# A change to a kernel

A Trainium2 kernel in Tile. Each change is traced through the code before it is run; then its result is given, and at the end why.

## The inputs

From the reference program:

~~~python
D_MODEL = 1024
BATCH = 1
SEQ = 1024
DEPTH = 2
GRID_W = 64
CTX_LEN = 256
EPS = 1e-6
DN_HEADS = 4
DN_DK = 128
DN_DV = 128
DN_CHUNK = 64
DN_CONV_W = 3
QK_W = DN_HEADS * DN_DK
V_W = DN_HEADS * DN_DV
QKV_W = 2 * QK_W + V_W
POOL_WINDOWS = (2, 4, 8, 16)
POOL_GROUP = D_MODEL // 8
POOL_WIDTH = len(POOL_WINDOWS) * POOL_GROUP
MIX_WIDTH = V_W + POOL_WIDTH
EVEN_IN = QKV_W + V_W + 4 * DN_HEADS + POOL_WIDTH
SC_CONV_W = 3
N_EXPERTS = 16
D_EXPERT = D_MODEL // 2
EC_CAPACITY_FACTOR = 2
N_EVEN = (DEPTH + 1) // 2
N_ODD = DEPTH // 2
kernel_name = "hybrid_dit_deltanet_pool_shortconv_ecmoe"
_drawn_inputs = setup_inputs
def setup_inputs(seed: int = 0) -> dict:
    key = jax.random.key(seed)
    ks = jax.random.split(key, 24)
    f32 = jnp.float32
    D = D_MODEL
    nrm = lambda k, shape, s: jax.random.normal(k, shape, f32) * s
    dt = jnp.exp(jax.random.uniform(ks[10], (N_EVEN, 2, DN_HEADS), f32, math.log(1e-3), math.log(1e-1)))
    return {
        "x": nrm(ks[0], (BATCH, SEQ, D), 1.0),
        "c": nrm(ks[1], (BATCH, D), 1.0),
        "ctx": nrm(ks[2], (BATCH, CTX_LEN, D), 1.0),
        "c_ctx": nrm(ks[3], (D,), 1.0),
        "ada_w": nrm(ks[4], (DEPTH, D, 6 * D), 0.5 * D ** -0.5),
        "ada_b": nrm(ks[5], (DEPTH, 6 * D), 0.02),
        "norm_mix": 1.0 + nrm(ks[6], (DEPTH, D), 0.02),
        "norm_ffn": 1.0 + nrm(ks[7], (DEPTH, D), 0.02),
        "norm_final": 1.0 + nrm(ks[8], (D,), 0.02),
        "ev_w_in": nrm(ks[9], (N_EVEN, D, EVEN_IN), D ** -0.5),
        "dn_conv": nrm(ks[11], (N_EVEN, DN_CONV_W, QKV_W), DN_CONV_W ** -0.5),
        "dn_a_log": jnp.log(jax.random.uniform(ks[12], (N_EVEN, 2, DN_HEADS), f32, 1.0, 16.0)),
        "dn_dt_bias": dt + jnp.log(-jnp.expm1(-dt)),
        "dn_norm": 1.0 + nrm(ks[13], (N_EVEN, DN_DV), 0.02),
        "pool_w": nrm(ks[14], (N_EVEN, len(POOL_WINDOWS), POOL_GROUP, POOL_GROUP), POOL_GROUP ** -0.5),
        "pool_scale": 1.0 + nrm(ks[15], (N_EVEN, POOL_WIDTH), 0.1),
        "ev_w_out": nrm(ks[16], (N_EVEN, MIX_WIDTH, D), MIX_WIDTH ** -0.5),
        "sc_w_in": nrm(ks[17], (N_ODD, D, 3 * D), D ** -0.5),
        "sc_conv": nrm(ks[18], (N_ODD, SC_CONV_W, D), SC_CONV_W ** -0.5),
        "sc_w_out": nrm(ks[19], (N_ODD, D, D), D ** -0.5),
        "router": nrm(ks[20], (DEPTH, D, N_EXPERTS), D ** -0.5),
        "w_gate": nrm(ks[21], (DEPTH, N_EXPERTS, D, D_EXPERT), D ** -0.5),
        "w_up": nrm(ks[22], (DEPTH, N_EXPERTS, D, D_EXPERT), D ** -0.5),
        "w_down": nrm(ks[23], (DEPTH, N_EXPERTS, D_EXPERT, D), D_EXPERT ** -0.5),
    }
def setup_inputs(seed=0):
    import zlib
    import numpy as np
    out = dict(_drawn_inputs(seed))
    spreads = {}
    factors = {'ctx': 6.469,
     'c_ctx': 8.0,
     'norm_mix': 3.894,
     'norm_ffn': 6.113,
     'norm_final': 3.005,
     'dn_norm': 8.0}
    for name, (base, spread) in spreads.items():
        noise = np.random.default_rng([zlib.crc32(name.encode()), seed]).standard_normal(out[name].shape)
        drawn = base * np.exp(spread * noise) if base else spread * noise
        out[name] = __import__('jax').numpy.asarray(drawn.astype(out[name].dtype))
    for name, factor in factors.items():
        out[name] = (out[name] * factor).astype(out[name].dtype)
    return out
~~~

## The kernel

This version passes the check below. Parts that the changes do not touch are left out, as marked.

~~~python
import math
from contextlib import ExitStack
import concourse.bass as bass
import concourse.tile as tile
from concourse import bass_utils, mybir
from concourse.masks import make_identity
from concourse._compat import with_exitstack
F32 = mybir.dt.float32
F32R = mybir.dt.float32r
F16 = mybir.dt.float16
BF16 = mybir.dt.bfloat16
I32 = mybir.dt.int32
# ... lines 13 to 17 left out
P = 128
D = 1024
KD = D // P
SEQ = 1024
# ... lines 22 to 24 left out
DE = 512
CAP = 2 * SEQ // NE
EPS = 1e-6
ROW = D + NE
GRAN = 2048
class Cycle:
    def __init__(self, *pools):
        self.pools = [p for p, n in pools for _ in range(n)]
        self.at = 0
    def next(self):
        self.at += 1
        return self.pools[(self.at - 1) % len(self.pools)]
    def tile(self, *a, **k):
        return self.next().tile(*a, **k)
class Weights:
    def __init__(self, co, raw, pool, size=GRAN, pool_share=6):
        self.co, self.raw, self.pool, self.size, self.pool_share, self.n = co, raw, pool, size, pool_share, 0
    def fetch(self, src, shape):
        t = self.raw.tile([P, self.size], F32, tag="raw", name=self.co.name("raw"))[:, : math.prod(shape)]
        t = t.rearrange("p (a b) -> p a b", a=shape[0])
        self.co.nc.sync.dma_start(t, src)
        return t
    def split(self, raw, lo_engine=None):
        co, nc = self.co, self.co.nc
        pool = self.pool.next() if isinstance(self.pool, Cycle) else self.pool
        hi, lo = (
            pool.tile([P, self.size], F32R, tag=tag, name=co.name(tag))[:, : math.prod(raw.shape[1:])].rearrange(
                "p (a b) -> p a b", a=raw.shape[1]
            )
            for tag in ("whi", "wlo")
        )
        n = raw.shape[1] // 2
        for part in (slice(0, n), slice(n, 2 * n)):
            self.n += 1
            e = nc.gpsimd if self.pool_share and self.n % self.pool_share == 0 else nc.vector
            nc.scalar.copy(hi[:, part], raw[:, part])
            (lo_engine or e).tensor_sub(lo[:, part], raw[:, part], hi[:, part])
        return hi, lo
    def scaled(self, raw, scale):
        n = raw.shape[1]
        s = scale.rearrange("p (o n) -> p o n", o=1).to_broadcast([P, n, raw.shape[2]])
        self.co.nc.vector.tensor_tensor(raw, raw, s, op=ALU.mult)
        return raw
    def load(self, src, shape, lo_engine=None):
        return self.split(self.fetch(src, shape), lo_engine)
class Core:
    def __init__(self, ctx, tc):
        self.tc, self.nc = tc, tc.nc
        nc = self.nc
        self.const = ctx.enter_context(tc.tile_pool(name="const", bufs=1))
        self.dram = ctx.enter_context(tc.tile_pool(name="scratch", bufs=1, space=DRAM))
        self.n = 0
        self.ident = self.const.tile([P, P], F32, name="ident")
        make_identity(nc, self.ident)
        self.ones = self.const.tile([P, P], F32, name="ones")
        nc.vector.memset(self.ones, 1.0)
        self.mhalf = self.const.tile([P, NT], F32, name="mhalf")
        nc.gpsimd.memset(self.mhalf, -0.5)
        self.half = self.const.tile([P, 16], F32, name="half")
        nc.gpsimd.memset(self.half, 0.5)
    def name(self, s):
        self.n += 1
        return f"{s}{self.n}"
    def split(self, hi, lo, src):
        nc = self.nc
        nc.scalar.copy(hi, src)
        nc.vector.tensor_sub(lo, src, hi)
# ... lines 92 to 96 left out
    def broadcast(self, pool, row):
        t = pool.tile([P, row.shape[0]], F32, name=self.name("bc"))
        self.nc.sync.dma_start(t, row.rearrange("(o n) -> o n", o=1).to_broadcast([P, row.shape[0]]))
# ... lines 100 to 107 left out
def route_constants(co, c, tmp):
    nc = co.nc
    co.iota1 = c.tile([P, P], F16, name="iota1")
    nc.gpsimd.iota(co.iota1, pattern=[[1, P]], base=1, channel_multiplier=0, allow_small_or_imprecise_dtypes=True)
    co.tokid = c.tile([P, NT], F16, name="tokid")
    nc.gpsimd.iota(co.tokid, pattern=[[P, NT]], base=0, channel_multiplier=1, allow_small_or_imprecise_dtypes=True)
# ... lines 114 to 125 left out
    co.same = c.tile([P, P], BF16, name="same")
    nc.vector.tensor_scalar(co.same, qf, pf, None, op0=ALU.is_equal)
# ... lines 128 to 130 left out
    co.cand0 = c.tile([P, 1], I32, name="cand0")
    nc.vector.tensor_scalar(co.cand0, c1, float(2**27), None, op0=ALU.mult)
    co.cstep = c.tile([P, 10], F32, name="cstep")
    for r in range(10):
        step = 2.0 ** (27 - 3 * r)
        nc.vector.tensor_scalar(
            co.cstep[:, r : r + 1], c1, (step / 8 - step) if r < 9 else -1.0, None, op0=ALU.mult
        )
    co.tri16 = c.tile([P, P], BF16, name="tri16")
# ... lines 140 to 143 left out
    co.one16 = c.tile([P, P], BF16, name="one16")
    nc.vector.memset(co.one16, 1.0)
class Moe:
    def __init__(self, ctx, co, li, router, w_gate, w_up, w_down, mods, table, acc, out_pool, lay_pool, v_pool, ps):
        self.co, self.li, self.nc = co, li, co.nc
        self.ctx = ctx
        tc = co.tc
        self.w = (w_gate, w_up, w_down)
        self.table, self.acc, self.rp = table, acc, lay_pool
        row = lambda i: mods[i * D : (i + 1) * D]
        self.a2 = co.broadcast(out_pool, row(4))
        self.sh2 = co.broadcast(out_pool, row(3))
        self.g2 = co.broadcast(lay_pool, row(5))
        self.v = v_pool.tile([P, SEQ], F32, name=f"v{li}")
        self.columns(mods, router, out_pool, ps)
        self.aff = self.rp.tile([P, NT, NE], F32, name=f"aff{li}")
        self.stream, self.ahead = self.granules(), []
    def columns(self, mods, router, pool, ps):
        co, nc = self.co, self.nc
        rows = pool.tile([2 * KD, P], F32, name=co.name("mod_rows"))
        nc.sync.dma_start(rows, mods[3 * D : 5 * D].rearrange("(k p) -> k p", p=P))
# ... lines 165 to 168 left out
        cols = pool.tile([P, 2, KD, 1], F32, name=co.name("mod_cols"))
# ... lines 170 to 180 left out
        co, nc = self.co, self.nc
        if half == 0:
            self.logits = ps.tile([P, 512], F32, tag="y", name=co.name("lg"))
        pt = ps.tile([P, 512], F32, tag="tr", name=co.name("pt"))
# ... lines 185 to 191 left out
    def route_tile(self, t, x, pool, ps):
        co, nc, lg = self.co, self.nc, self.logits
# ... lines 194 to 210 left out
        nc.vector.scalar_tensor_tensor(h[:, :D], x, r, self.a2, op0=ALU.mult, op1=ALU.mult)
        nc.gpsimd.tensor_tensor(h[:, :D], h[:, :D], self.sh2, op=ALU.add)
        nc.scalar.copy(h[:, D:], e[:, 0, :])
        nc.sync.dma_start(self.table[t * P : (t + 1) * P, :], h)
    def select(self, pool, ps):
        co, nc, aff = self.co, self.nc, self.aff
# ... lines 217 to 222 left out
        for r in range(10):
            step = 2.0 ** (27 - 3 * r)
# ... lines 225 to 228 left out
            pn = ps.tile([P, 512], F32, tag="tr", name=co.name("pn"))
            nc.tensor.matmul(pn[:, :1], co.same, ok, start=True, stop=True)
            nc.vector.tensor_scalar(delta, pn[:, :1], step, co.cstep[:, r : r + 1], op0=ALU.mult, op1=ALU.add)
# ... lines 232 to 234 left out
        pth = ps.tile([P, 512], F32, tag="tr", name=co.name("pth"))
# ... lines 236 to 242 left out
        pp = ps.tile([P, 512], F32, tag="tr", name=co.name("pp"))
# ... lines 244 to 251 left out
        self.slot = self.rp.tile([P, NT, NE], F16, name=f"slot{self.li}")
# ... lines 253 to 255 left out
    def gather(self, e, pool, ps):
        co, nc = self.co, self.nc
# ... lines 258 to 264 left out
        pi = ps.tile([P, 512], F32, tag="tr", name=co.name("pi"))
# ... lines 266 to 274 left out
        nc.scalar.copy(aff, xg[:, D + e : D + e + 1])
        return idx, aff, xg
    def transposed(self, xg, pool, ps):
        co, nc = self.co, self.nc
        xh = pool.tile([P, KD, P], F32R, tag="xh", name=co.name("xh"), bufs=2)
        xl = pool.tile([P, KD, P], F32R, tag="xl", name=co.name("xl"), bufs=2)
        for half in range(2):
            pt = ps.tile([P, 512], F32, tag="tr", name=co.name("pt"))
# ... lines 283 to 286 left out
            sl = slice(4 * half, 4 * half + 4)
            co.split(xh[:, sl, :].rearrange("p k t -> p (k t)"), xl[:, sl, :].rearrange("p k t -> p (k t)"), pt)
# ... lines 289 to 297 left out
    def prefetch(self, weights, n, lo_engine=None):
        for _ in range(n):
            self.ahead.append(weights.load(next(self.stream), (4, 512), lo_engine))
    def weight(self, weights):
        if not self.ahead:
            self.prefetch(weights, 1)
        return self.ahead.pop(0)
    def experts(self, pool, weights, ps, raws, before_last, scatter_last):
        co, nc = self.co, self.nc
        rows = [self.gather(e, pool, ps) for e in range(2)]
        ahead = self.transposed(rows[0][2], pool, ps)
        self.prefetch(weights, 4, nc.gpsimd)
        for e in range(NE):
            (idx, aff, _), (xh, xl) = rows.pop(0), ahead
            if e + 2 < NE:
                rows.append(self.gather(e + 2, pool, ps))
            if rows:
                ahead = self.transposed(rows[0][2], pool, ps)
            acts = []
            for w in range(2):
                pa = ps.tile([P, 512], F32, tag="gu", name=co.name("gu"))
                for half in range(2):
                    g = self.weight(weights)
                    for k in range(4):
# ... lines 322 to 337 stand in the diff
                for k in range(4):
                    co.mm3(py, (hh[:, k, :], hl[:, k, :]), (g[0][:, k, :], g[1][:, k, :]), k == 0, k == 3)
                sl = slice(half * 512, (half + 1) * 512)
                nc.vector.scalar_tensor_tensor(
                    y[:, sl], py, aff, self.g2[:, sl], op0=ALU.mult, op1=ALU.mult
                )
            if e == NE - 1:
                xs = self.sums(idx, y, raws, pool, ps, before_last(pool))
                if not scatter_last:
                    return xs
# ... lines 348 to 354 left out
        return xs
    def sums(self, idx, y, raws, pool, ps, done):
        co, nc = self.co, self.nc
        xs = []
        for t in range(0, NT, 2):
            pair = raws.tile([P, 2, D], F32, tag="raw", name=co.name("raw"))
            for j in range(2):
                nc.sync.dma_start(pair[:, j, :], self.acc[(t + j) * P : (t + j + 1) * P, :])
                xs.append(pair[:, j, :])
# ... lines 364 to 368 left out
        place, lo, hi = wide("xh"), wide("xl"), wide("xh")
        nc.vector.tensor_scalar(place, tokens, number, None, op0=ALU.is_equal)
        for half in range(2):
            sl = slice(half * 512, (half + 1) * 512)
            co.split(hi[:, sl], lo[:, sl], y[:, sl])
        for t, x in enumerate(xs):
            for half in range(2):
                sl = slice(half * 512, (half + 1) * 512)
                p = ps.tile([P, 512], F32, tag="gu", name=co.name("plast"))
                nc.tensor.matmul(p, place[:, t * P : (t + 1) * P], hi[:, sl], start=True, stop=False)
                nc.tensor.matmul(p, place[:, t * P : (t + 1) * P], lo[:, sl], start=False, stop=True)
# ... lines 380 to 382 left out
        return xs
def loaded(co, src, pool, loads):
    x = pool.tile([P, D], F32, tag="nx", name=co.name("nx"), bufs=4)
    loads.append(co.nc.sync.dma_start(x, src).ins)
    return x
def transposed_norm(co, tile, n, pool, ps, put, pair_done=lambda pair: None):
    nc = co.nc
    for pair in range(n):
        xs = []
        for j in range(2):
            x = tile(2 * pair + j)
            junk = pool.tile([P, D], BF16, tag="njunk", name=co.name("nj"), bufs=1)
            r = co.rstd(pool, x, D, junk)
            nc.vector.tensor_scalar(x, x, r, None, op0=ALU.mult)
            xs.append(x)
        for k2 in range(KD // 2):
            pt = ps.tile([P, 512], F32, tag="tr", name=co.name("pt"))
            for q in range(2):
                for j in range(2):
                    nc.tensor.transpose(
                        pt[:, (2 * q + j) * P : (2 * q + j + 1) * P],
                        xs[j][:, (2 * k2 + q) * P : (2 * k2 + q + 1) * P],
                        co.ident,
                    )
            for q in range(2):
                put(pair, 2 * k2 + q, pt[:, 2 * q * P : 2 * (q + 1) * P])
        if pair:
            pair_done(pair - 1)
    pair_done(n - 1)
def modulated(co, pool, hi, lo, ps, a, sh, engine=None):
    nc = co.nc
    n = ps.shape[-1]
    full = pool.tile([P, 256], F32, tag="full", name=co.name("full"), bufs=3)[:, :n]
    nc.vector.tensor_scalar(full, ps, a, sh, op0=ALU.mult, op1=ALU.add)
    nc.scalar.activation(hi, ps, AF.Identity, bias=sh, scale=a)
    (engine or nc.vector).tensor_sub(lo, full, hi)
def out_weights(w_out, ks, nh):
    return w_out[ks * P : (ks + 4) * P, nh * 512 : (nh + 1) * 512].rearrange("(k p) n -> p k n", p=P)
def split_tile(co, pool, srcs):
    n = sum(src.shape[1] for src in srcs)
    hi, lo = (pool.tile([P, n, P], F32R, tag=tag, name=co.name(tag), bufs=2) for tag in ("mh", "ml"))
    k = 0
    for src in srcs:
        sl = slice(k, k + src.shape[1])
        co.split(hi[:, sl, :], lo[:, sl, :], src)
        k = sl.stop
    return [(hi[:, k, :], lo[:, k, :]) for k in range(n)]
def out_project(co, t, mix, ws, x_src, pool, ps, done, half_done=lambda t, x, nh: None, tag="gu"):
    nc = co.nc
    st = {}
    def begin():
        st["mix"] = mix()
        st["x"] = x = pool.tile([P, D], F32, tag="ox", name=co.name("ox"), bufs=3)
        nc.sync.dma_start(x, x_src[t * P : (t + 1) * P, :])
    def half(nh):
        x, m = st["x"], st["mix"]
        py = ps.tile([P, 512], F32, tag=tag, name=co.name("po"))
# ... lines 440 to 442 left out
        sl = slice(nh * 512, (nh + 1) * 512)
        nc.vector.tensor_tensor(x[:, sl], x[:, sl], py, op=ALU.add)
        half_done(t, x, nh)
    return [begin, lambda: half(0), lambda: half(1), lambda: done(t, st["x"])]
def conv3(co, out, u, wcol):
    nc = co.nc
    n = out.shape[-1]
    nc.vector.tensor_scalar(out, u[:, 1 : n + 1], wcol(1), None, op0=ALU.mult)
# ... lines 451 to 462 stand in the diff
    hT = pool.tile([P, 2, KD, SEQ], F32R, name="h1T")
    def put(pair, k, pt):
        sl = slice(pair * 256, (pair + 1) * 256)
        modulated(co, norm_pool, hT[:, 0, k, sl], hT[:, 1, k, sl], pt, a[:, k : k + 1], sh[:, k : k + 1], nc.gpsimd)
    transposed_norm(co, lambda t: xs[t], NT // 2, norm_pool, ps, put)
    def project(g, j, half):
        p = ps.tile([P, 512], F32, tag="gu", name=co.name("pin"))
        for k in range(KD):
            ws = slice(j * P, (j + 1) * P)
            hs = slice(half * 512, (half + 1) * 512)
# ... lines 473 to 479 stand in the diff
        c2 = (
            last_pool.tile([P, 2, SEQ], F32, tag="raw", name=co.name("raw"))
            if last else pool.tile([P, 2, SEQ], F32, tag="cv", name=co.name("cv"))
        )
        us = [pool.tile([P, SEQ + 2], F32, tag="u", name=co.name("u"), bufs=2) for j in range(2)]
        for half in range(2):
            sl = slice(half * 512, (half + 1) * 512)
            for j in range(2):
                nc.scalar.copy(gc[:, j, sl], project(gs[0], j, half))
            for j in range(2):
                nc.vector.tensor_tensor(
                    us[j][:, 1 + half * 512 : 1 + (half + 1) * 512], gc[:, j, sl], project(gs[1], j, half), op=ALU.mult
                )
        for j, u in enumerate(us):
            nc.gpsimd.memset(u[:, 0:1], 0.0)
            nc.gpsimd.memset(u[:, SEQ + 1 : SEQ + 2], 0.0)
            conv3(co, c2[:, j, :], u, lambda tap: wcol(tap, 2 * pair + j))
        order = [(half, j) for half in range(2) for j in range(2)]
        for half, j in order if last else sorted(order, key=lambda o: o[1]):
            sl = slice(half * 512, (half + 1) * 512)
            nc.vector.tensor_tensor(c2[:, j, sl], c2[:, j, sl], project(gs[2], j, half), op=ALU.mult)
            if half and not last:
                nc.sync.dma_start(mixT[2 * pair + j], c2[:, j, :])
    return c2
H = 4
NL = NT
NC = NL + CTX // P
# ... lines 507 to 517 left out
def small_columns(co, rows, pool, ps):
    nc = co.nc
    total = sum(ap.shape[0] for _, ap in rows)
# ... lines 521 to 523 left out
    at, where = 0, {}
    for name, ap in rows:
        n = ap.shape[0]
# ... lines 527 to 529 left out
    p = ps.tile([P, 512], F32, tag="tr", name=co.name("prow"))
    nc.tensor.transpose(p[:, :P], t, co.ident)
    cols = co.const.tile([P, total], F32, name=co.name("cols"))
    nc.vector.tensor_copy(cols, p[:, :total])
    return {name: cols[:, a : a + n] for name, (a, n) in where.items()}
def ada_first(co, cs, ada_w0, cols, pool, raws, ps):
    nc = co.nc
    pa = ps.tile([P, 512], F32, tag="tr", name="ada_first")
    for k in range(KD):
        raw = raws.tile([P, KD * 264], F32, tag="raw", name=co.name("raw"))[:, : 2 * D]
        nc.sync.dma_start(raw, ada_w0[k * P : (k + 1) * P, : 2 * D])
        for j in range(4):
            nc.tensor.matmul(
                pa[32 * j : 32 * j + 32, :], cs[:, k, :], raw[:, j * 512 : (j + 1) * 512], start=k == 0, stop=k == KD - 1,
# ... lines 544 to 547 left out
    pt = ps.tile([P, 512], F32, tag="tr", name="ada_cols")
# ... lines 549 to 554 left out
    for s in range(2):
        nc.vector.tensor_tensor(grid(sh[:, :, s]), v[:, 0:2, :, s], grid(cols["ada_b"][:, 0:KD]), op=ALU.add)
        nc.vector.tensor_tensor(grid(a[:, :, s]), v[:, 2:4, :, s], grid(cols["ada_b"][:, KD : 2 * KD]), op=ALU.add)
        nc.vector.scalar_tensor_tensor(a[:, :, s], a[:, :, s], 1.0, cols["norm_mix0"], op0=ALU.add, op1=ALU.mult)
    return a, sh
def ada_blocks(co, cs, ada_w, ada_b, b, norm, mods, pool, raws, ps, tag, parts=1):
    nc = co.nc
    c0, w = b * 2 * D, 2 * D // parts
    st = {}
    def products(k):
        if k == 0:
# ... lines 566 to 568 left out
            nc.sync.dma_start(st["rows"][0:P:32, :], ada_b[c0 : c0 + 2 * D].rearrange("(j n) -> j n", j=4))
        for h in range(parts):
            raw = raws.tile([P, w], F32, tag="raw", name=co.name("raw"))
            nc.sync.dma_start(raw, ada_w[k * P : (k + 1) * P, c0 + h * w : c0 + (h + 1) * w])
            for j in range(w // 512):
                q = 32 * (h * w // 512 + j)
                nc.tensor.matmul(
                    st["p"][q : q + 32, :], cs[:, k, :], raw[:, j * 512 : (j + 1) * 512], start=k == 0, stop=k == KD - 1,
                    tile_position=(0, q),
                )
    def end():
        rows = st["rows"]
        if b == 2:
            st["norm"] = raws.tile([P, w], F32, tag="raw", name=co.name("raw"))[:, :512]
# ... lines 583 to 587 left out
        nc.sync.dma_start(mods[c0 : c0 + 2 * D].rearrange("(j n) -> j n", j=4), rows[0:P:32, :])
# ... lines 589 to 594 left out
    co.maskf = c.tile([P, P], F32, name="maskf")
    co.maskb = c.tile([P, P], F32, name="maskb")
    co.trif = c.tile([P, P], F32, name="trif")
    co.trib = c.tile([P, P], F32, name="trib")
# ... lines 599 to 622 left out
        p = ps.tile([P, 512], F32, tag="tr", name=co.name("pcnt"))
# ... lines 624 to 629 left out
class Mixer0:
    def __init__(self, co, aps, cols, hT):
        self.co, self.nc, self.aps, self.cols, self.hT = co, co.nc, aps, cols, hT
        d, c = co.dram, co.const
        self.d_q = d.tile([H, P, SEQ], F32, name="d_q")
        self.d_kT = d.tile([H, P, TOK], F32, name="d_kT")
        self.d_k = d.tile([H, P, NC, P], F32, name="d_k")
        self.d_v = d.tile([H, P, NC, P], F32, name="d_v")
        self.d_A = d.tile([H, P, 2, NL, P], F32, name="d_A")
        self.d_Y = d.tile([H, P, 2, NC, P], F32, name="d_Y")
        self.d_z = d.tile([H, P, SEQ], F32, name="d_z")
        self.mixT = d.tile([KD, P, SEQ], F32, name="d_mixT")
        self.gT = d.tile([H * NI, P], F32, name="d_gT")
        self.blk = d.tile([H, NI, 4, 1024], F32, name="d_blk")
        self.inv = d.tile([H, 2, 2, NC, 4, 1024], F32, name="d_inv")
        self.gates = c.tile([P, NC, 16], F32, name="gates")
        names = ("beta", "G", "eg", "neg", "ed", "cd", "bp", "bed")
        self.beta, self.G, self.eg, self.neg, self.ed, self.cd, self.bp, self.bed = (
            c.tile([P, H, 2, NC], F32, name=f"g_{n}") for n in names
        )
        self.rq = c.tile([P, H, NL], F32, name="g_rq")
    def w_in(self, c0, n):
        return self.aps["ev_w_in"][0][:, c0 : c0 + n].rearrange("(k p) n -> p k n", p=P)
    def by_token(self, pool, a, sh, gs, band, ps):
        co, nc, aps = self.co, self.nc, self.aps
# ... lines 655 to 671 left out
                    p = ps.tile([P, 512], F32, tag="gu", name=co.name("pg"))
# ... lines 673 to 680 left out
                    p = ps.tile([P, 512], F32, tag="gu", name=co.name("pp"))
# ... lines 682 to 707 left out
    def gating(self, pool, ps):
        co, nc, aps = self.co, self.nc, self.aps
        new = lambda s: pool.tile([P, H, 2, NC], F32, name=s)
# ... lines 711 to 726 left out
        p = ps.tile([P, 512], F32, tag="tr", name=co.name("pgs"))
# ... lines 728 to 730 left out
        pt = ps.tile([P, 512], F32, tag="tr", name=co.name("pgt"))
# ... lines 732 to 738 left out
        pr = ps.tile([P, 512], F32, tag="tr", name=co.name("pgr"))
# ... lines 740 to 743 left out
    def fetch(self, weights, c0):
        return weights.fetch(self.w_in(c0, P), (KD, P))
    def project(self, h, s, gs, cv, pool, ps):
        co, nc, hT = self.co, self.nc, self.hT
        t0, n = SPANS[s]
        whats = (0, 1, 2) if s < 2 else (1, 2)
        tap = lambda w, j: self.cols["dn_conv"][:, j * 12 + w * 4 + h : j * 12 + w * 4 + h + 1]
# ... lines 751 to 753 left out
                banks[w] = ps.tile([P, 512], F32, tag="gu", name=co.name("pq"))
# ... lines 755 to 760 left out
        def convolve(w):
# ... lines 762 to 774 left out
            if s == 1:
                first, last = cv[w][0], cv[w].pop(1)
# ... lines 777 to 789 left out
        co, nc, hT = self.co, self.nc, self.hT
# ... lines 791 to 793 left out
                banks[t0] = ps.tile([P, 512], F32, tag="gu", name=co.name("pz"))
# ... lines 795 to 810 left out
        co, nc = self.co, self.nc
# ... lines 812 to 831 left out
        co, nc = self.co, self.nc
# ... lines 833 to 899 left out
    def base(self, h, pool, engine):
        co, nc = self.co, self.nc
        R = 104
        flat = lambda t: t.rearrange("p r c -> p (r c)")
        st = {}
        def begin():
            new = lambda s: pool.tile([P, 32, 32], F32, tag=f"base{s}", name=co.name("base"))
# ... lines 907 to 918 left out
        def column(j):
            M, X = st["M"], st["X"]
            shape = [R, 31 - j, j + 1]
# ... lines 922 to 943 left out
    def invert(self, h, L, Ys, pool, ps):
        co, nc = self.co, self.nc
        st = {}
        at = lambda c: (L[c // 4], c % 4)
        def load():
            st["W"] = W = pool.tile([P, 2, 2, NC, 64], F32, tag="W", name=co.name("W"))
            nc.gpsimd.memset(W, 0.0)
            for b in range(4):
                sl = slice(32 * (b % 2), 32 * (b % 2) + 32)
                nc.sync.dma_start(
                    W[32 * b : 32 * b + 32, :, :, :, sl].rearrange("p w d c j -> p (w d c) j"),
                    self.inv[h].rearrange("w d c b (i j) -> b i (w d c) j", i=32)[b],
                )
        def halves(q, d):
            lo, hi = slice(q, q + 32), slice(q + 32, q + 64)
# ... lines 959 to 967 left out
        def first(c0, n):
# ... lines 969 to 981 left out
                st[w] = ps.tile([P, 512], F32, tag="tr", name=co.name("pinv"))
# ... lines 983 to 1027 left out
        nc, co = self.nc, self.co
# ... lines 1029 to 1046 left out
    def scan(self, heads, sets, outputs, pool, ps, loading=lambda: None):
        co, nc = self.co, self.nc
# ... lines 1049 to 1058 left out
        S = {}
        def step(s, i, d):
# ... lines 1061 to 1087 left out
            if s < NC - 1:
                new = pool.tile([P, P], F32, tag=f"S{i}{d}", name=co.name("S"), bufs=2)
                if old is None:
                    nc.vector.tensor_copy(new, p[:, 2, :])
                else:
                    nc.vector.scalar_tensor_tensor(new, old, col(self.cd), p[:, 2, :], op0=ALU.mult, op1=ALU.add)
                S[i, d] = new
# ... lines 1095 to 1103 left out
        for s in range(NC):
            steps += [lambda s=s, i=i, d=d: step(s, i, d) for i in range(len(heads)) for d in range(2)]
# ... lines 1106 to 1109 left out
    def head_output(self, h, O, outputs, pool, ps):
        co, nc = self.co, self.nc
        zs = outputs.tile([P, SEQ], F32, tag="zs", name=co.name("zs"), bufs=2)
        nc.sync.dma_start(zs, self.d_z[h])
        def chunks(cs):
# ... lines 1115 to 1128 left out
            for i, c in enumerate(cs):
                sl = slice(c * P, (c + 1) * P)
                nc.vector.scalar_tensor_tensor(
                    zs[:, sl], p[:, i * P : (i + 1) * P], self.cols["dn_norm"], zs[:, sl], op0=ALU.mult, op1=ALU.mult
                )
        return zs, chunks
class Psum:
    def __init__(self, ctx, tc, side=None, **bufs):
        self.pools = {}
        self.add(ctx, tc, side, **bufs)
    def add(self, ctx, tc, side=None, **bufs):
        for t, n in bufs.items():
            self.pools[t] = ctx.enter_context(
                tc.tile_pool(name=f"ps_{t}", bufs=n, space=PSUM, side=side, reuse_waits="tile")
            )
    def tile(self, shape, dt, tag, **k):
        return self.pools[tag].tile(shape, dt, tag=tag, **k)
@with_exitstack
def hybrid_dit_kernel(stack, tc, aps):
    nc = tc.nc
    out = aps["out"]
    co = Core(stack, tc)
    delta_constants(co)
    mods = [co.dram.tile([6 * D], F32, name=f"mods{i}") for i in range(2)]
    tables = [co.dram.tile([SEQ, ROW], F32, name=f"table{i}") for i in range(2)]
    accs = [co.dram.tile([SEQ, D], F32, name=f"acc{i}") for i in range(2)]
    part = co.dram.tile([SEQ, D], F32, name="part")
    mix1 = co.dram.tile([KD - 2, P, SEQ], F32, name="d_mix1")
    kp = lambda ap: ap.rearrange("(k p) -> k p", p=P)
    def urgent(steps, offset=1000):
        def early(step):
            with tc.high_priority(offset):
                step()
        return [lambda step=step: early(step) for step in steps]
    pooled = lambda name, bufs=1, side="left": tc.tile_pool(name=name, bufs=bufs, side=side, reuse_waits="tile")
    with ExitStack() as sa:
        ps = Psum(sa, tc, side="right", tr=2, pa=2)
        sg = ExitStack()
        ps.add(sg, tc, side="left", gu=3, ad=1)
        rows = [
            ("c", kp(aps["c"][0])),
            ("c_ctx", kp(aps["c_ctx"])),
            ("ada_b", kp(aps["ada_b"][0][0 : 2 * D])),
            ("norm_mix0", kp(aps["norm_mix"][0])),
            ("dn_conv", aps["dn_conv"][0].rearrange("t (k p) -> (t k) p", p=P)),
            ("pool_scale", kp(aps["pool_scale"][0])),
            ("dn_norm", aps["dn_norm"]),
            ("norm_mix1", kp(aps["norm_mix"][1])),
            ("sc_conv", aps["sc_conv"][0].rearrange("t (k p) -> (t k) p", p=P)),
        ]
        right = ExitStack()
        hT = right.enter_context(pooled("ht", side="right")).tile([P, 2, KD, TOK], F32R, name="hT")
        mx = Mixer0(co, aps, None, hT)
        cs = co.const.tile([P, KD, 32], F32, name="cs")
        nc.vector.memset(cs, 0.0)
        with ExitStack() as left:
            wz = left.enter_context(pooled("wz", 2))
            pj = left.enter_context(pooled("pj"))
            with ExitStack() as sr:
                raws = sr.enter_context(pooled("rawz", 3, "right"))
                with pooled("start") as st:
                    cols = mx.cols = small_columns(co, rows, st, ps)
                    nc.scalar.activation(cs[:, :, 0], cols["c"], AF.Silu)
                    nc.scalar.activation(cs[:, :, 1], cols["c_ctx"], AF.Silu)
                    band = band_matrices(co, pj, ps)
                    a, sh = ada_first(co, cs, aps["ada_w"][0], cols, st, raws, ps)
                nc.vector.memset(cs[:, :, 1], 0.0)
                weights = Weights(co, raws, wz, KD * 264, pool_share=2)
                gs = [weights.load(mx.w_in(c0, 264), (KD, 264)) for c0 in (G0, G0 + 264)]
            ada_steps = lambda li, b, *a: ada_blocks(
                co, cs, aps["ada_w"][li], aps["ada_b"][li], b, aps["norm_ffn"][li], mods[li], *a
            )
            loads = mx.by_token(pj, a, sh, gs, band, ps)
            proj = right.enter_context(pooled("proj", side="right"))
            weights = Weights(co, right.enter_context(pooled("wraw", 3, "right")), right.enter_context(pooled("wq", 3, "right")), KD * P, pool_share=0)
            fetch = lambda h: [
                mx.fetch(weights, c0)
                for c0 in ([w * 512 + h * P for w in range(3)] if h < H else [Z0 + h * P for h in range(H - 1)])
            ]
            with tc.issue_after(loads[5]):
                gs = {0: [weights.split(raw) for raw in fetch(0)]}
            mx.gating(pj, ps)
        left = ExitStack()
        heads = left.enter_context(pooled("heads"))
        raws = left.enter_context(pooled("adaraw", 2))
        ada = [[]] + [ada_steps(0, b, proj, raws, ps, "ad", 2) for b in (1, 2)]
        cv = {h: [[], [], []] for h in range(H)}
        E = {h: [] for h in range(H)}
        project = lambda h, s: mx.project(h, s, gs[h], cv[h], proj, ps)
# ... lines 1218 to 1221 left out
        ahead = fetch(1)
        weave(project(0, 1), mx.decays(0, E[0], heads))
        base = []
        for h in range(H):
            gs[h + 1] = [weights.split(ahead.pop(0))]
            weave(project(h, 2), front(h, 0), base[-3:])
            gs[h + 1] += [weights.split(raw) for raw in ahead]
            before = invert(h - 1) if h else []
            base = front(h, 2) + urgent(mx.base(h, heads, nc.vector if h >= H - 2 else nc.gpsimd), 300)
            if h + 1 < H:
                weave(project(h + 1, 0), front(h, 1), before[:8], ada[h][:4])
                ahead = fetch(h + 2)
# ... lines 1234 to 1236 left out
        z = lambda h: mx.project_z(h, gs[H], heads, ps)
        last = mx.fetch(weights, Z0 + 3 * P)
        n = len(base) - 33
        weave(z(0)[:5], urgent(front(H - 1, 1) + base[:n]))
        weave(z(0)[5:] + [lambda: gs[H].append(weights.split(last))] + z(1) + z(2) + z(3), urgent(base[n:]), before)
        right.close()
        sg.close()
        ps.add(sa, tc, side="left", sc=4)
        route = stack.enter_context(pooled("route", side="right"))
        with ExitStack() as right:
            pool = right.enter_context(pooled("scan0", side="right"))
            route_constants(co, route, pool)
            sets = right.enter_context(pooled("sets0", side="right"))
            zs, steps = mx.scan((0, 1), sets, pool, pool, ps)
            n = len(steps) // 2
            weave(steps[:n], urgent(invert(H - 1)))
            weave(steps[n:])
            for h in range(2):
                nc.sync.dma_start(mx.mixT[h], zs[h])
        left.close()
        wpa = stack.enter_context(pooled("wpa", 2, "right"))
        raws = stack.enter_context(pooled("raw", 4, "right"))
        weights = Weights(co, raws, wpa)
        mix0 = ExitStack()
        outputs = mix0.enter_context(pooled("mix", side="right"))
        out_pool = mix0.enter_context(pooled("pass", side="right"))
        with ExitStack() as s:
            sets = s.enter_context(pooled("sets1"))
            scan1 = s.enter_context(pooled("scan1"))
            w_out = aps["ev_w_out"][0]
            raw_out = []
            zs23, steps = mx.scan(
                (2, 3), sets, outputs, scan1, ps,
                lambda: raw_out.extend(weights.fetch(out_weights(w_out, 4, nh), (4, 512)) for nh in range(2)),
# ... lines 1271 to 1273 left out
            g1 = co.broadcast(outputs, mods[0][2 * D : 3 * D])
            ws = [[weights.split(weights.scaled(raw, g1[:, nh * 512 : (nh + 1) * 512]))] for nh, raw in enumerate(raw_out)]
            def pooled_mix(t):
                m = out_pool.tile([P, 4, P], F32, tag="mt", name=co.name("mt"))
                nc.sync.dma_start(m, mx.mixT[4:, :, t * P : (t + 1) * P].rearrange("k p t -> p k t"))
                return split_tile(co, out_pool, [m])
            keep = lambda t, x: nc.sync.dma_start(part[t * P : (t + 1) * P, :], x)
            pass1 = [
                step
                for t in range(NT)
                for step in out_project(co, t, lambda t=t: pooled_mix(t), ws, aps["x"][0], out_pool, ps, keep, tag="tr")
# ... lines 1285 to 1294 stand in the diff
            with pooled("out") as pool:
                make = lambda: Moe(
# ... lines 1297 to 1313 stand in the diff
        ]
        moe = make()
        order = (3, 4, 2, 5, 1, 6, 0, 7)
        for t in order:
            ts = slice(t * P, (t + 1) * P)
            srcs = [zs01[:, :, ts]] + [z[:, ts].rearrange("p (o t) -> p o t", o=1) for z in zs23]
            for step in out_project(
                co, t, lambda: split_tile(co, out_pool, srcs), ws, part, out_pool, ps,
                lambda t, x: moe.route_tile(t, x, pool, ps), lambda t, x, nh: moe.route_half(t, x, nh, pool, ps),
# ... lines 1323 to 1334 stand in the diff
            ts = slice(t * P, (t + 1) * P)
            m = pool.tile([P, KD - 2, P], F32, tag="mt", name=co.name("mt"), bufs=2)
            nc.sync.dma_start(m, mix1[:, :, ts].rearrange("k p t -> p k t"))
            return split_tile(co, pool, [m, mix1_last[:, :, ts]])
        for t in range(NT):
            steps = out_project(
                co, t, lambda t=t: mix(t), ws, accs[0], pool, ps, lambda t, x: moe[0].route_tile(t, x, pool, ps),
                lambda t, x, nh: moe[0].route_half(t, x, nh, pool, ps),
            )
            tiles.append(steps)
        tiles[0].pop(0)()
        tiles[1].pop(0)()
        moe.append(make())
        for steps in tiles:
            for step in steps:
                step()
        return moe[0]
    def other0(pool, ps):
        with pooled("ada1") as rows:
# ... lines 1354 to 1363 stand in the diff
        t = small.tile([2 * KD, P], F32, name="mod1_rows")
        nc.sync.dma_start(t, mods[1][0 : 2 * D].rearrange("(k p) -> k p", p=P))
        p = ps.tile([P, 512], F32, tag="tr", name="pmod1")
        nc.tensor.transpose(p[:, : 2 * KD], t, co.ident[: 2 * KD, : 2 * KD])
        sh1 = small.tile([P, KD], F32, name="sh1")
        a1 = small.tile([P, KD], F32, name="a1")
        nc.vector.tensor_copy(sh1, p[:, :KD])
        nc.vector.scalar_tensor_tensor(a1, p[:, KD : 2 * KD], 1.0, cols["norm_mix1"], op0=ALU.add, op1=ALU.mult)
# ... lines 1372 to 1381 stand in the diff
                weights.scaled(weights.fetch(out_weights(aps["sc_w_out"][0], ks, nh), (4, 512)), g1[:, nh * 512 : (nh + 1) * 512])
                for ks in (0, 4)
            ]
            for nh in range(2)
        ]
    def final_norm(pool):
        nf = pool.tile([P, ROW], F32, tag="xg", name="norm_final", bufs=2)[:, :D]
        nc.sync.dma_start(nf, aps["norm_final"].rearrange("(o n) -> o n", o=1).to_broadcast([P, D]))
        def done(t, x):
            r = co.rstd(pool, x, D, pool.tile([P, D], F16, tag="oh", name=co.name("junk"), bufs=2))
# ... lines 1392 to 1398 stand in the diff
    "w_up", "w_down",
]
_OUTS = [((1, SEQ, D), "float32")]
def kernel(**inputs):
    import numpy as _np
    import concourse.bacc as _bacc
    import concourse.tile as _tile
# ... lines 1406 to 1409 left out
    for name in _INS:
        a = _np.ascontiguousarray(inputs[name])
        arrays[f"in_{name}_dram"] = a
        args[name] = nc.dram_tensor(f"in_{name}_dram", a.shape, _mybir.dt.from_np(a.dtype), kind="ExternalInput").ap()
    for i, (shape, dtype) in enumerate(_OUTS):
        dt = _mybir.dt.from_np(_np.dtype(dtype))
        args["out"] = nc.dram_tensor(f"out_{i}_dram", shape, dt, kind="ExternalOutput").ap()
# ... lines 1417 to 1420 left out
~~~

## The check

Each version is built for the chip and then run in the instruction-level simulator with its race detector on. The run must end, and the outputs must be finite and agree with the reference within bounds. A version can fail by a data race, a semaphore race, a deadlock, NaN or inf, wrong values, a read of memory that it has not written, or a refusal by the build. The simulator fills memory that was never written with NaN and refuses most reads of bytes that still belong to an earlier tile. Tile gives a tile its slot at its first write; tiles of one tag take their slots in the order in which the code first writes them, while other ready work may be reordered; a deadlock over slots is found when the kernel is built.

## Change 1, to the kernel above

~~~diff
--- before.py
+++ after.py
@@ -322,16 +322,16 @@
                         kk = 4 * half + k
                         co.mm3(pa, (xh[:, kk, :], xl[:, kk, :]), (g[0][:, k, :], g[1][:, k, :]), kk == 0, kk == KD - 1)
                 acts.append(pa)
-            sg = pool.tile([P, DE], F32, tag="sg", name=co.name("sg"), bufs=2)
+            sg = pool.tile([P, DE], F32, tag="sg", name=co.name("sg"), bufs=1)
             nc.scalar.activation(sg, acts[0], AF.Silu)
             nc.vector.tensor_tensor(sg, sg, acts[1], op=ALU.mult)
             pt = ps.tile([P, 512], F32, tag="tr", name=co.name("pt"))
             for k in range(4):
                 nc.tensor.transpose(pt[:, k * P : (k + 1) * P], sg[:, k * P : (k + 1) * P], co.ident)
-            hh = pool.tile([P, 4, P], F32R, tag="hh", name=co.name("hh"), bufs=2)
-            hl = pool.tile([P, 4, P], F32R, tag="hl", name=co.name("hl"), bufs=2)
+            hh = pool.tile([P, 4, P], F32R, tag="hh", name=co.name("hh"), bufs=1)
+            hl = pool.tile([P, 4, P], F32R, tag="hl", name=co.name("hl"), bufs=1)
             co.split(hh.rearrange("p k t -> p (k t)"), hl.rearrange("p k t -> p (k t)"), pt)
-            y = pool.tile([P, D], F32, tag="y", name=co.name("y"), bufs=2)
+            y = pool.tile([P, D], F32, tag="y", name=co.name("y"), bufs=1)
             for half in range(2):
                 g = self.weight(weights)
                 py = ps.tile([P, 512], F32, tag="y", name=co.name("py"))
@@ -451,12 +451,8 @@
     nc.vector.scalar_tensor_tensor(out, u[:, 0:n], wcol(0), out, op0=ALU.mult, op1=ALU.add)
     nc.vector.scalar_tensor_tensor(out, u[:, 2 : n + 2], wcol(2), out, op0=ALU.mult, op1=ALU.add)
 def short_conv_weights(weights, w_in, pair):
-    return [
-        weights.load(
-            w_in[:, s * D + pair * 256 : s * D + (pair + 1) * 256].rearrange("(k p) n -> p k n", p=P), (KD, 256)
-        )
-        for s in (1, 2, 0)
-    ]
+    cols = lambda s: slice(s * D + pair * 256, s * D + (pair + 1) * 256)
+    return [weights.fetch(w_in[:, cols(s)].rearrange("(k p) n -> p k n", p=P), (KD, 256)) for s in (1, 2, 0)]
 def short_conv_in(ctx, co, xs, a, sh, wcol, w_in, mixT, weights, first, norm_pool, last_pool, ps, other):
     nc, tc = co.nc, co.tc
     pool = ctx.enter_context(tc.tile_pool(name="sc", bufs=1))
@@ -473,7 +469,7 @@
             co.mm3(p, (g[0][:, k, ws], g[1][:, k, ws]), (hT[:, 0, k, hs], hT[:, 1, k, hs]), k == 0, k == KD - 1)
         return p
     for pair in range(KD // 2):
-        gs = short_conv_weights(weights, w_in, pair) if pair else first
+        gs = [weights.split(raw) for raw in short_conv_weights(weights, w_in, pair)] if pair else first
         other(pair)
         gc = pool.tile([P, 2, SEQ], F32, tag="gc", name=co.name("gc"), bufs=1)
         last = pair == KD // 2 - 1
@@ -1285,10 +1281,10 @@
             ]
             for step in steps + pass1:
                 step()
-    def feed_forward(li, start, buffers, other=lambda pool, ps: None, before_last=None):
+    def feed_forward(li, start, other=lambda pool, ps: None, before_last=None):
         with ExitStack() as s:
             ps = Psum(s, tc, tr=2, gu=4, y=2)
-            wpb = s.enter_context(pooled("wpb", buffers[0]))
+            splits = [*kept_splits, (s.enter_context(pooled("wpb", 2 - li)), 2 - li)]
             lay = s.enter_context(pooled("lay"))
             sv = ExitStack()
             v = sv.enter_context(pooled("v"))
@@ -1297,17 +1293,17 @@
                     s, co, li, aps["router"][li], aps["w_gate"][li], aps["w_up"][li], aps["w_down"][li], mods[li],
                     tables[li], accs[li], pool, lay, v, ps,
                 )
-                moe = start(make, wpb, pool, ps)
-            wpx = s.enter_context(pooled("wpx", buffers[1], "right"))
+                moe = start(make, splits, pool, ps)
+            raws_on = s.enter_context(pooled("raw_on", 5, "right"))
             with pooled("beside", 4) as pool, pooled("sel") as sel:
                 moe.select(sel, ps)
                 other(pool, ps)
             sv.close()
             pool = s.enter_context(pooled("exp"))
-            weights = Weights(co, shared[1], Cycle((wpa, 2), shared[0], (wpx, buffers[1]), (wpb, buffers[0])))
-            return moe.experts(pool, weights, ps, shared[1], before_last, li == 0)
-    def start0(make, wpb, pool, ps):
-        weights = Weights(co, raws, wpb)
+            weights = Weights(co, Cycle(*kept_raws, (raws_on, 5)), Cycle(*splits))
+            return moe.experts(pool, weights, ps, mixed_raws(), before_last, li == 0)
+    def start0(make, splits, pool, ps):
+        weights = Weights(co, raws, splits[-1][0])
         ws = [
             [weights.split(weights.scaled(weights.fetch(out_weights(w_out, 0, nh), (4, 512)), g1[:, nh * 512 : (nh + 1) * 512]))]
             for nh in range(2)
@@ -1323,12 +1319,10 @@
             ):
                 step()
         mix0.close()
-        shared.append((stack.enter_context(pooled("wps", 1, "right")), 1))
-        more = stack.enter_context(pooled("more", 2, "right"))
-        shared.append(Cycle((raws, 4), (more, 2)))
+        kept_raws.append((stack.enter_context(pooled("more", 2, "right")), 2))
         return moe
-    def start1(make, wpb, pool, ps):
-        weights = Weights(co, shared[1], Cycle((wpa, 2), shared[0], (wpb, 1)))
+    def start1(make, splits, pool, ps):
+        weights = Weights(co, mixed_raws(), Cycle(*splits))
         ws = [[weights.split(raw) for raw in half] for half in raw_out1]
         moe, tiles = [], []
         def mix(t):
@@ -1354,10 +1348,16 @@
             for step in ada_steps(1, 0, rows, pool, ps, "gu"):
                 step()
     def before_last(pool):
-        weights = Weights(co, shared[1], Cycle((wpa, 2), shared[0]))
-        first.append((weights, short_conv_weights(weights, aps["sc_w_in"][0], 0)))
-    shared, first = [], []
-    xs = feed_forward(0, start0, (2, 1), other0, before_last)
+        raw = short_conv_weights(Weights(co, mixed_raws(), None), aps["sc_w_in"][0], 0)
+        split = Weights(co, None, wpa).split
+        first.extend([split(raw[0]), split(raw[1]), raw[2]])
+    kept_splits, kept_raws, kept_cycle, first = [(wpa, 2)], [(raws, 4)], [], []
+    def mixed_raws():
+        if not kept_cycle:
+            kept_cycle.append(Cycle(*kept_raws))
+        return kept_cycle[0]
+    xs = feed_forward(0, start0, other0, before_last)
+    kept_splits.append((stack.enter_context(pooled("wps", 1, "right")), 1))
     with ExitStack() as s:
         ps = Psum(s, tc, tr=2, gu=6)
         small = s.enter_context(tc.tile_pool(name="mod1", bufs=1, reuse_waits="tile"))
@@ -1372,10 +1372,11 @@
         tap = lambda j, k: cols["sc_conv"][:, j * KD + k : j * KD + k + 1]
         def other1(pair):
             if pair in (1, 2):
-                for step in ada_steps(1, pair, small, shared[1], ps, "gu"):
+                for step in ada_steps(1, pair, small, mixed_raws(), ps, "gu"):
                     step()
-        weights, gs = first[0]
-        mix1_last = short_conv_in(s, co, xs, a1, sh1, tap, aps["sc_w_in"][0], mix1, weights, gs, small, shared[1], ps, other1)
+        weights = Weights(co, mixed_raws(), Cycle(*reversed(kept_splits)))
+        gs = [*first[:2], weights.split(first[2])]
+        mix1_last = short_conv_in(s, co, xs, a1, sh1, tap, aps["sc_w_in"][0], mix1, weights, gs, small, mixed_raws(), ps, other1)
         g1 = co.broadcast(small, mods[1][2 * D : 3 * D])
         raw_out1 = [
             [
@@ -1392,7 +1393,7 @@
             nc.vector.scalar_tensor_tensor(x, x, r, nf, op0=ALU.mult, op1=ALU.mult)
             nc.sync.dma_start(out[0][t * P : (t + 1) * P, :], x)
         return done
-    feed_forward(1, start1, (1, 2), before_last=final_norm)
+    feed_forward(1, start1, before_last=final_norm)
 _INS = [
     "x", "c", "ctx", "c_ctx", "ada_w", "ada_b", "norm_mix", "norm_ffn", "norm_final", "ev_w_in", "dn_conv", "dn_a_log",
     "dn_dt_bias", "dn_norm", "pool_w", "pool_scale", "ev_w_out", "sc_w_in", "sc_conv", "sc_w_out", "router", "w_gate",
~~~

### Trace

**Step 1. The hunks in order.**
- `experts`: tags `sg`, `hh`, `hl`, `y` go from `bufs=2` to `bufs=1`.
- `short_conv_weights`: now returns three unsplit fetches of shape (8, 256), order s = 1, 2, 0.
- `short_conv_in`: splits those raws itself for pairs 1 to 3; pair 0 uses `first`.
- `feed_forward`: `buffers` is gone. `splits` holds the kept pools plus `wpb` (2 slots for li 0, 1 for li 1). `wpx` gives way to `raw_on` with 5 slots on the right. The experts fetch from a Cycle over `raws`, `more`, `raw_on`.
- `start0`: uses `splits[-1][0]`, no longer opens `wps`, and puts `more` into `kept_raws`.
- `start1`: uses `mixed_raws()` and `Cycle(*splits)`.
- `before_last`: three fetches, two splits into `wpa`, and one raw kept. `wps` opens after layer 0.
- Short conv caller: new `weights`, with `gs` finished by splitting `first[2]`.
- Last call: argument list.

**Step 2. Single buffers in `experts`.** Can expert e+1 need `sg`, `hh`, `hl` or `y` before expert e is done with it? Expert e writes `sg` by the `Silu` activation, multiplies it, and transposes it into `pt`. `hh`/`hl` are written by `co.split` and read by the `py` products. `y` is written by two `scalar_tensor_tensor` and read by the scatter or by `sums`. For e = 0, 7 and 15 no printed reader of these tiles stands behind the next expert's first write of the same tag. The loop carries only `rows` and `ahead` (`idx, aff, _` and `xh, xl`). `sums(idx, y, ...)` reads the y of e = 15, which has no successor. The scatter in lines 348 to 354 is not printed. One slot costs overlap, and Tile orders the reuse.

**Step 3. `raw` slots through `before_last` and `sums`.** `mixed_raws()` is first called in layer 0's `moe.experts(...)` argument, after `start0` appended `more`. It is therefore a Cycle of 6: indices 0 to 3 are `raws`, 4 and 5 are `more`. `before_last(pool)` is evaluated before the body of `sums`. Draws 0, 1, 2 are the three fetches, all from `raws`. Draws 0 and 1 are read by `split` at once and become free. Draw 2 is kept. `sums` then draws 3 (`raws`), 4 and 5 (`more`), and 6, which is index 0 (`raws`). Held together: `raws` has raw[2], pair 0 and pair 3, three of 4; `more` has two of 2. Do the four pairs overrun? No: draw 6 needs only one free slot in `raws`, and one is free even before draws 0 and 1 are both split.

**Step 4. Split slots for `first`.** `Weights(co, None, wpa).split` with a plain pool takes both `wpa` slots. `wpa` is last used by expert 15's granules, whose products precede this in the code, and `ahead` is empty: 16 × 6 = 96 granules are popped, 4 of them prefetched. Size 2048 equals 8 × 256. The counter `n` runs 1 to 4, so every subtract is on `nc.vector`. `raw=None` is not touched by `split`. `before_last` returns None. The old version's `first.append` in a plain statement gave None as well, so `sums` gets the same `done`.

**Step 5. Pool nesting and lifetime.** Right side: `wpa`, `raw`, then `mix` and `pass`, closed by `mix0.close()`, then `more`, then `raw_on` in `s`. `s` closes `raw_on` on return, and only then `wps` opens on `stack`. That is last in, first out. Could a kept tile live in `raw_on`? `xs` and raw[2] come from `mixed_raws()`, which never includes `raw_on`, and `first[0:2]` lie in `wpa`. The kept tiles outlive `s`.

**Step 6. Short conv.** `Cycle(*reversed(kept_splits))` is `wps`, `wpa`, `wpa`. `weights.split(first[2])` takes `wps`, and pair 1 takes `wpa`, `wpa`, `wps`, as do pairs 2 and 3. Pair 1's splits wait for pair 0's products, all earlier in the code. Raw draws for pair 1 are 7, 8, 9, indices 1, 2, 3, all `raws`. By then `first[2]` is split and `transposed_norm` has consumed `xs`, both ahead in the code, so three slots are obtainable. Order (1, 2, 0) still matches `gs[0]`, `gs[1]`, `gs[2]`.

**Step 7. The long-held raws afterwards.** `other1(1)` draws 8 (10 to 17), pair 2 draws 18 to 20, `other1(2)` draws 8 plus the norm tile (21 to 29), pair 3 draws 30 to 32, and `c2` is draw 33, index 3, `raws`. The four `raw_out1` tiles are draws 34 to 37: `more`, `more`, `raws`, `raws`. Held: `raws` 3 of 4, `more` 2 of 2. No cycle of waits arises. `start1` splits four raws into `wpa`, `wpa`, `wps`, `wpb`, exactly four slots, freed before the experts begin. Layer 1's `sums` draws 38 to 41: two `raws`, two `more`.

**Step 8. Two Cycles over the same pools.** The experts' Cycle of 11 starts at index 0, while `mixed_raws` keeps its own counter. A slot is bound to a pool, not to a counter, so overlap makes one wait until a slot is freed. Each expert raw is freed by its own split, and splits wait for products of earlier granules. All edges point backwards.

**Step 9. Space.** Layer 0 experts: before, `wps` 16 KiB and `wpx` 16; after, `raw_on` 5 × 8 = 40, so +8 KiB. `exp` loses 2 + 2 + 2 + 4 = 10 KiB, net −2. Layer 1: `wpx` 32 becomes 40, +8 against −10. In the `beside`/`sel` phase the +8 KiB is not offset. Large pools there: 32768 × 3 + 16384 + 40960 = 155648 bytes. Printed constants, route and lay tiles are about 13.8 KB, `beside` is 4 × 8192 and `v` 4096, giving about 206.3 KB (206300 bytes) against about 212,800. The `ada1` rows and `sel` tiles are in lines left out, so the total cannot be formed. This remains the open risk.

**Step 10. Names and arguments.** `shared` and `buffers` have no printed use left. `kept_splits`, `kept_raws` and `first` are bound before `feed_forward(0, ...)`. `start(make, splits, pool, ps)` matches both starts. Positional `other0, before_last` land rightly. No new operand touches PSUM from GpSimd: `split` works on SBUF raws.

**Step 11. Weighing.** No order, index or lifetime fault was found. The riskiest new access is raw[2], held unsplit across `sums` and the closing of `s`. It closes on `raw = short_conv_weights(Weights(co, mixed_raws(), None), ...)`, whose pools outlive layer 0. A space refusal during `select` is the remaining doubt. The forecast is a pass.

Verdict before the run: it passes the check (chance of passing: 77 in 100).

### Result

The version passed the check.

## Why change 1 passed

A near version deadlocked:

~~~text
DeadlockException: Deadlock detected!
Tile raw1864_11480 (needed by I-11481, InstDMACopy from kernel.py::46) is waiting for a slot of tag 'raw' of pool 'raw_more' (bufs=3); all of that tag's slots are held by raw1844_11131, raw1845_11137, raw1862_11473.
Tile raw1728_10375 (needed by I-10376, InstDMACopy from kernel.py::361) is waiting for a slot of tag 'raw' of pool 'raw' (bufs=6); all of that tag's slots are held by raw1719_10345, raw1721_10352, raw1723_10359, raw1725_10366, raw1726_10369, raw1727_10372.
[cut]
~~~

From that version to this one (the hunks that bear on the fault; 7 others are left out):

~~~diff
--- before.py
+++ after.py
@@ -48,9 +47,11 @@
     def split(self, raw, lo_engine=None):
         co, nc = self.co, self.co.nc
-        def new(pool, tag):
-            t = pool.tile([P, self.size], F32R, tag=tag, name=co.name(tag))[:, : math.prod(raw.shape[1:])]
-            return t.rearrange("p (a b) -> p a b", a=raw.shape[1])
-        hi = new(self.hi, "whi")
-        lo = new(self.lo, "wlo") if self.lo else raw.bitcast(F32R)
+        pool = self.pool.next() if isinstance(self.pool, Cycle) else self.pool
+        hi, lo = (
+            pool.tile([P, self.size], F32R, tag=tag, name=co.name(tag))[:, : math.prod(raw.shape[1:])].rearrange(
+                "p (a b) -> p a b", a=raw.shape[1]
+            )
+            for tag in ("whi", "wlo")
+        )
         n = raw.shape[1] // 2
         for part in (slice(0, n), slice(n, 2 * n)):
@@ -451,10 +452,6 @@
     nc.vector.scalar_tensor_tensor(out, u[:, 2 : n + 2], wcol(2), out, op0=ALU.mult, op1=ALU.add)
 def short_conv_weights(weights, w_in, pair):
-    return [
-        weights.load(
-            w_in[:, s * D + pair * 256 : s * D + (pair + 1) * 256].rearrange("(k p) n -> p k n", p=P), (KD, 256)
-        )
-        for s in (1, 2, 0)
-    ]
+    cols = lambda s: slice(s * D + pair * 256, s * D + (pair + 1) * 256)
+    return [weights.fetch(w_in[:, cols(s)].rearrange("(k p) n -> p k n", p=P), (KD, 256)) for s in (1, 2, 0)]
 def short_conv_in(ctx, co, xs, a, sh, wcol, w_in, mixT, weights, first, norm_pool, last_pool, ps, other):
     nc, tc = co.nc, co.tc
@@ -1256,7 +1251,7 @@
                 nc.sync.dma_start(mx.mixT[h], zs[h])
         left.close()
-        his = stack.enter_context(pooled("hi", 2, "right"))
-        raws = stack.enter_context(pooled("raw", 6, "right"))
-        weights = Weights(co, raws, his)
+        wpa = stack.enter_context(pooled("wpa", 2, "right"))
+        raws = stack.enter_context(pooled("raw", 4, "right"))
+        weights = Weights(co, raws, wpa)
         mix0 = ExitStack()
         outputs = mix0.enter_context(pooled("mix", side="right"))
@@ -1307,10 +1301,8 @@
             sv.close()
             pool = s.enter_context(pooled("exp"))
-            weights = Weights(
-                co, Cycle(*raw_pools, (raws_in, buffers[1]), (raws_on, buffers[2])), Cycle(*hi_pools, (his_in, buffers[0]))
-            )
-            return moe.experts(pool, weights, ps, Cycle(*raw_pools), before_last, li == 0)
-    def start0(make, his_in, pool, ps):
-        weights = Weights(co, raws, his_in)
+            weights = Weights(co, Cycle(*kept_raws, (raws_on, 5)), Cycle(*splits))
+            return moe.experts(pool, weights, ps, mixed_raws(), before_last, li == 0)
+    def start0(make, splits, pool, ps):
+        weights = Weights(co, raws, splits[-1][0])
         ws = [
             [weights.split(weights.scaled(weights.fetch(out_weights(w_out, 0, nh), (4, 512)), g1[:, nh * 512 : (nh + 1) * 512]))]
@@ -1328,9 +1320,8 @@
                 step()
         mix0.close()
-        hi_pools.append((stack.enter_context(pooled("hi_more", 1, "right")), 1))
-        raw_pools.append((stack.enter_context(pooled("raw_more", 3, "right")), 3))
+        kept_raws.append((stack.enter_context(pooled("more", 2, "right")), 2))
         return moe
-    def start1(make, his_in, pool, ps):
-        weights = Weights(co, Cycle(*raw_pools), Cycle(*hi_pools, (his_in, 1)))
+    def start1(make, splits, pool, ps):
+        weights = Weights(co, mixed_raws(), Cycle(*splits))
         ws = [[weights.split(raw) for raw in half] for half in raw_out1]
         moe, tiles = [], []
@@ -1358,8 +1349,14 @@
                 step()
     def before_last(pool):
-        weights = Weights(co, Cycle(*raw_pools), Cycle(*hi_pools))
-        first.append((weights, short_conv_weights(weights, aps["sc_w_in"][0], 0)))
-    hi_pools, raw_pools, first = [(his, 2)], [(raws, 6)], []
-    xs = feed_forward(0, start0, (2, 2, 3), other0, before_last)
+        raw = short_conv_weights(Weights(co, mixed_raws(), None), aps["sc_w_in"][0], 0)
+        split = Weights(co, None, wpa).split
+        first.extend([split(raw[0]), split(raw[1]), raw[2]])
+    kept_splits, kept_raws, kept_cycle, first = [(wpa, 2)], [(raws, 4)], [], []
+    def mixed_raws():
+        if not kept_cycle:
+            kept_cycle.append(Cycle(*kept_raws))
+        return kept_cycle[0]
+    xs = feed_forward(0, start0, other0, before_last)
+    kept_splits.append((stack.enter_context(pooled("wps", 1, "right")), 1))
     with ExitStack() as s:
         ps = Psum(s, tc, tr=2, gu=6)
@@ -1376,8 +1373,9 @@
         def other1(pair):
             if pair in (1, 2):
-                for step in ada_steps(1, pair, small, Cycle(*raw_pools), ps, "gu"):
+                for step in ada_steps(1, pair, small, mixed_raws(), ps, "gu"):
                     step()
-        weights, gs = first[0]
-        mix1_last = short_conv_in(s, co, xs, a1, sh1, tap, aps["sc_w_in"][0], mix1, weights, gs, small, Cycle(*raw_pools), ps, other1)
+        weights = Weights(co, mixed_raws(), Cycle(*reversed(kept_splits)))
+        gs = [*first[:2], weights.split(first[2])]
+        mix1_last = short_conv_in(s, co, xs, a1, sh1, tap, aps["sc_w_in"][0], mix1, weights, gs, small, mixed_raws(), ps, other1)
         g1 = co.broadcast(small, mods[1][2 * D : 3 * D])
         raw_out1 = [
~~~

The tightest place is the `raw` tag between the last expert and the short convolution. `before_last` fetches three weight tiles, then `sums` takes four pairs from the same pools. Here `mixed_raws()` hands out one Cycle of six for both. `split(raw[0])` and `split(raw[1])` free their raws, since `lo` has its own `wlo` tile. Pool `raw` then holds `raw[2]`, pair 0 and pair 3, three of 4; `more` holds two pairs of 2.

The near version built a fresh `Cycle(*raw_pools)` for each, so both began in pool `raw` with 6 slots, and `lo` was `raw.bitcast(F32R)`, which keeps a raw until its products are done. The three weights and the first three pairs filled it. The message lists raw1719, raw1721, raw1723 (most likely the weights, a `whi` name between each), then raw1725, raw1726, raw1727, with raw1728 waiting at the `sums` load. The weights free only after `project`, which needs `hT` from every pair, the fourth included.

The rule is the message's: a tile waits while all slots of its tag are held. The `raw_more` wait is not pinned; the message is cut. Which of the two repairs alone would suffice is not run. The build stops, so nothing reaches a chip.

The trace in hindsight. The forecast was right. Step 3 decided it: one Cycle of six, draws 3 to 6 for the pairs, two weight raws freed by their splits, three of 4 and two of 2 held. Steps 4 and 6 support it with the `wpa` and `wps` slots, and the draw numbers of step 7 recount correctly up to 41. The last clause of step 3 needs a limit: draws 0 to 3 fill all four slots of `raw`, so draw 6 finds a free slot only once one of them has been released, as the split of draw 0 or draw 1 does. Step 2 rested on left-out scatter lines, and step 9 on left-out `sel` and `ada1` tiles, so its total was an estimate. The pass settles both doubts for this build: the space fits and the single buffers bring no reported race.

To carry over. When long-held tiles and a later burst draw on the same pools, count the held slots per pool with each Cycle's own starting index. Check too whether a split releases its source or keeps it until the products are done.
